# A change to a kernel

A Trainium2 kernel in raw Bass. Each change is traced through the code before it is run; then its result is given, and at the end why.

## The inputs

From the reference program:

~~~python
D_MODEL = 1024
BATCH = 1
SEQ = 512
DEPTH = 1
N_ATTN_HEADS = 8
HEAD_DIM = 64
ATTN_WIDTH = N_ATTN_HEADS * HEAD_DIM
N_CONV_GROUPS = 8
CONV_GROUP_DIM = 64
CONV_WIDTH = N_CONV_GROUPS * CONV_GROUP_DIM
CONV_KSIZE = 3
D_FF = 2816
Q_BLOCK = 128
N_SUBLAYERS = 3
N_MOD = 3
EPS = 1e-6
FFN_RES_WEIGHT = 0.5
MIX_IN_WIDTH = 3 * CONV_WIDTH + 3 * ATTN_WIDTH + 2 * D_MODEL
CHUNK = 64
PLE_DIM = 256
GMLP_GROUPS = 8
GMLP_GROUP_DIM = 128
GMLP_WIDTH = GMLP_GROUPS * GMLP_GROUP_DIM
GMLP_BLOCK = 128
FOX_HEADS = 16
FOX_HEAD_DIM = 64
FOX_WIDTH = FOX_HEADS * FOX_HEAD_DIM
CONV_WIDTH_2 = 3
N_BRANCH = 2
IN_COLS = 2 * GMLP_WIDTH + 3 * FOX_WIDTH + FOX_HEADS + N_BRANCH * D_MODEL
_drawn_inputs = setup_inputs
def setup_inputs(seed=0):
    out = dict(first_inputs(seed))
    for name, value in second_inputs(seed + 1).items():
        if name != "x":
            out[name + "_2"] = value
    return out
def setup_inputs(seed=0):
    import zlib
    import numpy as np
    out = dict(_drawn_inputs(seed))
    spreads = {}
    factors = {'norm1_g': 8.0,
     'norm2_g': 6.278,
     'b_merge': 8.0,
     'norm3_g': 45.82,
     'norm_mix_g_2': 4.313,
     'gmlp_ln_g_2': 8.0,
     'gmlp_ln_b_2': 8.0,
     'norm_ffn_g_2': 12.215,
     'conv_b_2': 12.459,
     'norm_ple_g_2': 200.0,
     'norm_final_g_2': 22.534,
     'gmlp_b_s_2': 3.014,
     'p_2': 8.0,
     'w_ple_2': 8.0,
     'w_ple_gate_2': 8.0}
    for name, (base, spread) in spreads.items():
        noise = np.random.default_rng([zlib.crc32(name.encode()), seed]).standard_normal(out[name].shape)
        drawn = base * np.exp(spread * noise) if base else spread * noise
        out[name] = __import__('jax').numpy.asarray(drawn.astype(out[name].dtype))
    for name, factor in factors.items():
        out[name] = (out[name] * factor).astype(out[name].dtype)
    return out
~~~

## The kernel

This version passes the check below. Parts that the changes do not touch are left out, as marked.

~~~python
from contextlib import ExitStack
import numpy as np
from concourse import mybir
ACT = mybir.ActivationFunctionType
ALU = mybir.AluOpType
F32 = mybir.dt.float32
F32R = mybir.dt.float32r
BF16 = mybir.dt.bfloat16
P = 128
T = 512
D = 1024
ND = D // P
NFF = 22
HALF = NFF // 2
NB = T // P
# ... lines 16 to 38 left out
class Queue:
# ... lines 40 to 43 left out
    def wait(self, *tokens):
        for sem, value in tokens:
            if self.seen.get(id(sem), 0) < value:
                self.seen[id(sem)] = value
                self.prog.append((None, sem.handle, value))
    def do(self, fn, sig=True):
        if not sig:
            self.prog.append((fn, None, 0))
            return None
        self.prog.append((fn, self.sem.handle, 1))
        return self.sem.bump(1)
    def dma(self, fn, sem):
        self.prog.append((fn, sem.handle, 16))
# ... lines 57 to 65 left out
class Tile:
    def __init__(self, name, hi, lo, tok_h, tok_l, slot):
        self.name, self.hi, self.lo = name, hi, lo
        self.tok_h, self.tok_l, self.slot = tok_h, tok_l, slot
class Pair:
    def __init__(self, hi, lo, n):
        self.hi, self.lo = hi, lo
        self.tok_h = [[None, None] for _ in range(n)]
        self.tok_l = [[None, None] for _ in range(n)]
# ... lines 75 to 81 stand in the diff
def block_kernel(nc, io):
    ctx = ExitStack()
    base = (nc.sbuf_base + 63) // 64 * 64
    def sb(name, shape, dt, at):
        return nc.alloc_sbuf_tensor_at(name, shape, dt, offset=base + at)
    def semaphore(name):
        return Sem(ctx.enter_context(nc.semaphore(name)))
    at = 0
    hres = sb("hres", [P, ND, T], F32, at); at += 16 * KB
# ... lines 91 to 136 left out
    def ar(name, shape, dt, kb):
        return sb(name, shape, dt, arena + int(kb * KB))
# ... lines 139 to 150 left out
    act_hi = ar("act_hi", [P, HALF, T], F32R, 0)
    act_lo = ar("act_lo", [P, HALF, T], F32R, 22)
    ff_s = [ar(f"ff_s{i}", [P, T], F32, 44 + 2 * i) for i in range(3)]
    ff_a = [ar(f"ff_a{i}", [P, T], F32, 50 + 2 * i) for i in range(3)]
    ff_c = [ar(f"ff_c{i}", [P, T], F32, 56 + 2 * i) for i in range(3)]
    qs_t = [[ar(f"qs{s}{p}", [P, T], F32R, 10 * s + 2 * p) for p in range(2)] for s in range(2)]
    ks_t = [[ar(f"ks{s}{p}", [P, T], F32R, 10 * s + 4 + 2 * p) for p in range(2)] for s in range(2)]
    kl_t = [ar(f"kl{s}", [P, T], F32R, 10 * s + 8) for s in range(2)]
    v_a = ar("v_a", [P, NB, T], F32, 20)
# ... lines 160 to 168 stand in the diff
    sg_a = [ar(f"sg_a{i}", [P, T], F32, 72 + 2 * i) for i in range(2)]
    sb_t = [ar(f"sb_t{i}", [P, 1536], F32, 56 + 6 * i) for i in range(2)]
    sp_hi = ar("sp_hi", [P, 1536], F32R, 68)
    sp_lo = ar("sp_lo", [P, 1536], F32R, 74)
    cv_v = ar("cv_v", [P, T + 2], F32, 80)
    cv_y = ar("cv_y", [P, T], F32, 82.5)
    v_b = [ar(f"v_b{i}", [P, NB, T], F32, (64, 20)[i]) for i in range(2)]
    ob_f = ar("ob_f", [P, ND, T], F32, 32)
# ... lines 177 to 200 left out
    bank = [ctx.enter_context(nc.psum_tensor(f"bank{i}", [P, T], F32)) for i in range(8)]
    bank_free = [[] for _ in range(8)]
# ... lines 203 to 206 left out
    pe = Queue(semaphore("s_pe"))
    act = Queue(semaphore("s_act"))
    dve = Queue(semaphore("s_dve"))
    pool = Queue(semaphore("s_pool"))
    def mm(out, lhsT, rhs, start, stop, sig=False):
        return pe.do(lambda e: e.matmul(out, lhsT, rhs, start=start, stop=stop, skip_group_check=True), sig)
    def tr(out, in_, sig=False):
        return pe.do(lambda e: e.transpose(out, in_, ident[:, :]), sig)
    def actv(out, in_, func, **kw):
        return act.do(lambda e: e.activation(out, in_, func, **kw))
    def tt(out, a, b, op, q=dve):
        return q.do(lambda e: e.tensor_tensor(out, a, b, op))
# ... lines 219 to 230 left out
    def table(i):
        act.do(lambda e: e.add_instruction(mybir.InstLoadActFuncSet(
            name=nc.get_next_instruction_name(), engine=mybir.EngineType.Activation, ins=[], outs=[],
            act_func_set_id=i)), sig=False)
# ... lines 235 to 239 left out
    def split_to(hi, lo, src, tok, free=(), q=dve):
        act.wait(tok, *free)
        th = actv(hi, src, ACT.Copy)
        q.wait(tok, th)
        tl = tt(lo, src, f32(hi), ALU.subtract, q)
        return th, tl
    stream = []
    raw_sem = [semaphore(f"s_raw{i}") for i in range(N_RAW + N_MORE)]
    raw_free = [[] for _ in range(N_RAW)]
# ... lines 249 to 253 left out
    split_free = [[] for _ in range(N_SPLIT)]
    st = {"load": 0, "prep": 0, "split": 0, "take": 0, "hold": 0}
    ready = []
    mod_tok = {}
    def weight(name, src, n=1024):
        stream.append(("w", name, src, n))
    def ada(col):
        stream.append(("a", col, io["w_ada"][col], D))
    def load_next():
# ... lines 263 to 265 left out
        _, _, src, n = stream[i]
# ... lines 267 to 271 left out
    def prep_next(q=dve):
        i = st["prep"]
        kind, name, _, n = stream[i]
        raw, tok, free = raw_slot(i)
        raw = raw[:, 0:n]
        if kind == "a":
# ... lines 278 to 280 left out
            t = dve.do(lambda e: e.tensor_tensor_reduce(raw, raw, cact[:, :], 1.0, bias, ALU.mult, ALU.add, dst))
            mod_tok[name] = t
            free[:] = [t]
        else:
            k = st["split"] % N_SPLIT
            st["split"] += 1
            hi, lo = w_hi[k][:, 0:n], w_lo[k][:, 0:n]
            th, tl = split_to(hi, lo, raw, tok, split_free[k], q)
            split_free[k] = None
            free[:] = [tl]
            ready.append(Tile(name, hi, lo, th, tl, k))
# ... lines 292 to 294 left out
    def pump():
        while st["prep"] < len(stream) and st["prep"] != st["hold"]:
            if stream[st["prep"]][0] == "w" and split_free[st["split"] % N_SPLIT] is None:
                return
            prep_next()
    def take(name):
        if st["take"] >= len(ready):
            pump()
        t = ready[st["take"]]
        st["take"] += 1
        assert t.name == name, (t.name, name)
        return t
    def release(tile, tok):
        split_free[tile.slot] = [tok]
    class Banks:
        def __init__(self, ids):
            self.ids, self.i = ids, 0
        def next(self):
            b = self.ids[self.i % len(self.ids)]
            self.i += 1
            return b
    def open_bank(b):
        pe.wait(*bank_free[b])
        bank_free[b] = None
    def one(b, piece, part, rhs, half, start, stop):
        kc, tile, col = piece
        c = FULL if half is None else HALVES[half]
        w = (tile.lo if part == 1 else tile.hi)[:, col:col + P]
        x = (rhs.lo if part == 2 else rhs.hi)[:, kc, c]
        toks = (rhs.tok_l if part == 2 else rhs.tok_h)[kc]
        pe.wait(tile.tok_l if part == 1 else tile.tok_h)
        pe.wait(*(toks if half is None else toks[half:half + 1]))
        return mm(bank[b][:, c], w, x, start, stop, sig=stop)
    def single(b, pieces, rhs, half=None, tail=0):
        open_bank(b)
        cut = len(pieces) - tail
        order = [(p, part) for part in (0, 1, 2) for p in pieces[:cut]]
        order += [(p, part) for part in (0, 1, 2) for p in pieces[cut:]]
        for j, (p, part) in enumerate(order):
            yield one(b, p, part, rhs, half, j == 0, j == len(order) - 1)
    class Outer:
        def __init__(self, outs, rhs):
            self.outs, self.rhs = outs, rhs
            for b, _ in outs:
                open_bank(b)
        def chunk(self, k, half=None):
            toks = []
            for b, pieces in self.outs:
                for part in (0, 2, 1):
                    start = k == 0 and part == 0 and half != 1
                    stop = k == len(pieces) - 1 and part == 1
                    t = one(b, pieces[k], part, self.rhs, half, start, stop)
                toks.append(t)
# ... lines 348 to 355 left out
    def dense(names, rhs, banks, evac):
        for i, name in names:
            t = take(name)
            b = banks.next()
            for tok in single(b, chunks(t), rhs):
                yield
            release(t, tok)
            evac(i, b, tok)
            pump()
    def natural(names, lhs, banks, evac):
        bs = [banks.next() for _ in range(NB)]
        for b in bs:
            open_bank(b)
        toks = [None] * NB
        for j, name in enumerate(names):
            tile = take(name)
            for x in range(2):
                k = 2 * j + x
                for i, b in enumerate(bs):
                    for part in (0, 2, 1):
                        w = (tile.lo if part == 2 else tile.hi)[:, T * x:T * (x + 1)]
                        a = (lhs.lo if part == 1 else lhs.hi)[:, k, P * i:P * (i + 1)]
                        pe.wait(tile.tok_l if part == 2 else tile.tok_h)
                        pe.wait(*(lhs.tok_l if part == 1 else lhs.tok_h)[k])
                        end = part == 1 and x == 1 and (i == NB - 1 or j == len(names) - 1)
                        t = mm(bank[b][:, :], a, w, k == 0 and part == 0, k == 2 * len(names) - 1 and part == 1,
                               sig=end)
                        if end:
                            toks[i] = t
                        yield
            release(tile, t)
            if j < len(names) - 1:
                pump()
        for i, (b, tok) in enumerate(zip(bs, toks)):
            evac(i, b, tok)
        pump()
    def drain(gen):
        for _ in gen:
            pass
    def weave(main, steps, per, skip=0):
        due = float(skip)
        alive = True
        for s in [[]] + steps:
            for f in s:
                f()
            while alive and due >= 1:
                due -= 1
                try:
                    next(main)
                except StopIteration:
                    alive = False
            due += per
        drain(main)
    h_tok = [[None, None] for _ in range(ND)]
# ... lines 410 to 412 left out
    def stat(d, half=None, fold=False, adder=pool):
        hs = (0, 1) if half is None else (half,)
        c = FULL if half is None else HALVES[half]
        if half is None and d == ND - 2 and adder is pool:
            pump()
# ... lines 418 to 436 left out
    def sums(half, fold=False):
# ... lines 438 to 445 left out
        for i in range(2):
            c = 256 * half + P * i
            for j, (tile, w, col) in enumerate(group):
                t = mm(out[:, 256 + col + i:257 + col + i], tile[:, c:c + P], w[:, :], i == 0 and j == 0, True,
                       sig=i == 1 and j == len(group) - 1)
# ... lines 451 to 466 left out
    def spread(half, col, toks, start):
        b = 6 + half
        pe.wait(id_tok, *toks)
        for i in range(2):
            w = col[:, 2 * half + i:2 * half + i + 1].to_broadcast([P, P])
            t = mm(bank[b][:, P * i:P * (i + 1)], w, ident[:, :], start and i == 0, True, sig=i == 1)
        return t
    class Normed:
# ... lines 475 to 485 left out
        def high(self, d):
# ... lines 487 to 489 left out
            self.tx = stt(x, hres[:, d, c], self.gain(d), bank[6 + self.half][:, 0:256], ALU.mult, ALU.mult)
            act.wait(self.tx, *self.free)
            dst = self.u.hi[:, d, c]
# ... lines 493 to 496 left out
            self.u.tok_h[d][self.half] = t
            if d == ND - 1:
                bank_free[6 + self.half] = [self.tx]
        def low(self, d):
            c, s = HALVES[self.half], d % 4
            x, hi = u0[s][:, :], f32(self.u.hi[:, d, c])
            dve.wait(self.u.tok_h[d][self.half], *self.free)
            if self.shift:
                t = stt(self.u.lo[:, d, c], x, self.shift(d), hi, ALU.add, ALU.subtract)
            else:
                t = tt(self.u.lo[:, d, c], x, hi, ALU.subtract)
            self.u.tok_l[d][self.half] = t
            u0_free[s] = [t]
    u0_free = [[] for _ in range(4)]
    u_free = [[], []]
    def last_halves(last, rhs, banks, evac, fold=False):
        table(SQRT)
        for d, pieces, _ in last:
            b = banks.next()
# ... lines 516 to 519 left out
        def all_second():
            for d, pieces, tiles in last:
                b = banks.next()
                for tok in single(b, pieces, rhs, 1):
                    yield
                ends.append((d, b, tok))
                for t in tiles:
                    release(t, tok)
        gen = all_second()
        total = sum(3 * len(p) for _, p, _ in last)
        def some(n):
            for _ in range(n):
                next(gen, None)
# ... lines 533 to 537 left out
        drain(gen)
        return it, ends
    def boundary(last, rhs, banks, evac, gain, shift, names, fold=False):
# ... lines 541 to 546 left out
        tiles = [take(x) for x in names]
        bs = [banks.next() for _ in tiles]
        a.need(2)
        p = Outer([(b, chunks(t)) for b, t in zip(bs, tiles)], u)
# ... lines 551 to 562 left out
        for k in range(ND):
            b.need(k)
            p.chunk(k, 1)
            if k == 2:
                pump()
        for t, tok in zip(tiles, p.toks):
            release(t, tok)
        return u, bs, p.toks
    s_free = [[] for _ in range(3)]
    a_free = [[] for _ in range(3)]
    c_free = [[] for _ in range(3)]
    act_free = [()]
    def swiglu(m, bg, tg, bu, tu, s):
# ... lines 576 to 579 left out
        t2 = tt(ff_a[s][:, :], ff_s[s][:, :], bank[bu][:, :], ALU.mult)
# ... lines 581 to 583 left out
    def conv_into(dst, b, tok, m):
# ... lines 585 to 587 left out
        for k in (1, 0):
            n = 2 - k
            dve.wait(t)
            t = stt(dst[:, n:T], bank[b][:, 0:T - n], w[k], dst[:, n:T], ALU.mult, ALU.add)
        bank_free[b] = [t]
        return t
    def convglu(m, bg, tg, bu, tu, s):
# ... lines 595 to 601 left out
        t2 = tt(ff_a[s][:, :], ff_s[s][:, :], ff_c[s][:, :], ALU.mult)
        s_free[s] = c_free[s] = [t2]
        return t2
    def ffn_tiles(tag, w_gu, w_dn, first=0, between=lambda: None):
        for h in range(2):
            for m in range(HALF * h, HALF * (h + 1)):
                if m >= first:
                    weight(f"{tag}g{m}", io[w_gu][m])
                    weight(f"{tag}u{m}", io[w_gu][NFF + m])
                between()
            for d in range(ND):
                weight(f"{tag}d{h}{d}a", io[w_dn][d, h, :, 0:768], 768)
                weight(f"{tag}d{h}{d}b", io[w_dn][d, h, :, 768:1408], 640)
                between()
    def ffn(tag, u, bs, toks, banks, glue, evac, also={}):
        for h in range(2):
            a = Pair(act_hi, act_lo, HALF)
            for i in range(HALF):
                m = HALF * h + i
                b2, t2 = list(bs[2 * m:2 * m + 2]), list(toks[2 * m:2 * m + 2])
                for x in "gu"[len(b2):]:
                    t = take(f"{tag}{x}{m}")
                    b = banks.next()
                    tok = finish(single(b, chunks(t), u))
                    release(t, tok)
                    b2.append(b)
                    t2.append(tok)
                s = m % 3
                t = glue(m, b2[0], t2[0], b2[1], t2[1], s)
                th, tl = split_to(act_hi[:, i, :], act_lo[:, i, :], ff_a[s][:, :], t, act_free[0])
                a.set(i, th, tl)
                a_free[s] = [th, tl]
                pump()
# ... lines 635 to 638 left out
            for d in range(ND):
                ta, tb = take(f"{tag}d{h}{d}a"), take(f"{tag}d{h}{d}b")
# ... lines 641 to 643 left out
                b = banks.next()
                tok = finish(single(b, pieces, a, tail=1 if d == 0 else 0))
                release(ta, tok)
                release(tb, tok)
                evac(h, d, b, tok)
                if h == 0 or d < ND - 2:
                    pump()
            act_free[0] = (tok,)
    def last_dense(names, rhs, banks, evac):
        tiles = [take(x) for x in names[:3]]
        bs = [banks.next() for _ in tiles]
        p = Outer([(b, chunks(t)) for b, t in zip(bs, tiles)], rhs)
        for k in range(ND):
            p.chunk(k)
        for i, (b, t, tok) in enumerate(zip(bs, tiles, p.toks)):
            release(t, tok)
            evac(i, b, tok)
        pump()
        drain(dense([(i, names[i]) for i in range(3, 6)], rhs, banks, evac))
        tiles = [take(x) for x in names[6:]]
        return [(6 + i, chunks(t), (t,)) for i, t in enumerate(tiles)]
    def residual(d, b, tok, half, col=None):
        c = FULL if half is None else HALVES[half]
        dve.wait(tok, *(h_tok[d] if half is None else h_tok[d][half:half + 1]))
        if col is None:
            t = tt(hres[:, d, c], bank[b][:, c], hres[:, d, c], ALU.add)
        else:
            t = stt(hres[:, d, c], bank[b][:, c], col, hres[:, d, c], ALU.mult, ALU.add)
# ... lines 672 to 676 left out
    def evac_queries(c, b, tok, scale):
# ... lines 678 to 683 left out
        for p in range(2):
            own, other = slice(64 * p, 64 * p + 64), slice(64 - 64 * p, 128 - 64 * p)
            t = stt(qs_t[s][p][other, :], bank[b][own, :], scale, f32(qs_t[s][p][own, :]), ALU.mult, ALU.subtract)
        bank_free[b] = [t]
        qk_tok["q", c] = t
    def evac_keys(c, b, tok):
# ... lines 690 to 695 left out
        for p in range(2):
            own = slice(64 * p, 64 * p + 64)
            t = tt(kl_t[s][own, :], bank[b][own, :], f32(ks_t[s][p][own, :]), ALU.subtract)
# ... lines 699 to 703 left out
    def score(out, c, p, queries, keys, keys_on_rows, start, stop=False, sig=False):
# ... lines 705 to 707 left out
        mm(out, *((k, q) if keys_on_rows else (q, k)), start, False)
        q, k = qs_t[s][p][own, queries], kl_t[s][own, keys]
        return mm(out, *((k, q) if keys_on_rows else (q, k)), False, stop, sig=sig)
# ... lines 711 to 718 left out
    weight("pt", io["pt"])
    weight("ple0", io["w_ple"][0])
    weight("ple1", io["w_ple"][1])
    st["hold"] = len(stream)
    first_outs = ("g0", "u0", "g1", "u1", "g2", "u2")
    for i, c in enumerate(first_cols):
        ada(c)
        if i in (1, 3, 5):
            for x in first_outs[i - 1:i + 1]:
                weight("1" + x, io["w_gu_1"][(NFF if x[0] == "u" else 0) + int(x[1])])
    ffn_tiles("1", "w_gu_1", "w_dn_1", first=3, between=some_ada)
    for j in (12, 16, 13, 17):
# ... lines 731 to 737 stand in the diff
    for j in range(4):
        weight(f"co{j}", io["w_co"][j])
    for j in range(4):
        weight(f"ao{j}", io["w_ao"][j])
    for j in range(32, 40):
        weight(f"m{j}", io["w_mix"][j])
    for j in range(ND):
        weight(f"wo{j}", io["w_o1"][j])
    assert not ada_left
# ... lines 747 to 756 stand in the diff
    for j in MIX2:
        weight(f"n{j}", io["w_in"][j])
    for j in range(8):
        weight(f"ng{j}", io["w_in_g"][j])
    for j in range(8):
        weight(f"ba{j}", io["w_ba"][j])
    for j in range(8):
        weight(f"bb{j}", io["w_bb"][j])
    for j in range(8, 16):
        weight(f"ng{j}", io["w_in_g"][j])
    for j in range(8):
        weight(f"xo{j}", io["w_o2"][j])
    ffn_tiles("3", "w_gu_3", "w_dn_3")
    for j in range(8):
        weight(f"pg{j}", io["w_pg"][j])
    in_sems = []
    def load(q, dst, src, *waits):
        q.wait(*waits)
        s = semaphore(f"s_in{len(in_sems)}")
        in_sems.append(s)
        return q.dma(lambda e: e.dma_start(dst, src), s)
    vec_tok = load(act, vecs[:, :], io["vecs"])
    load_next()
    load_next()
    for i in range(4):
        t = load(sp, hres[:, 2 * i:2 * i + 2, :], io["xt"][:, 2 * i:2 * i + 2, :])
        h_tok[2 * i] = [t, t]
        h_tok[2 * i + 1] = [t, t]
    c_tok = load(sp, cact[:, :], io["c"].to_broadcast([P, D]))
# ... lines 786 to 806 left out
    banks = Banks([0, 1, 2, 3, 4, 5])
# ... lines 808 to 811 left out
    tp, wt = take("pt"), [take("ple0")]
    pt = Pair(tp.hi.rearrange("p (k t) -> p k t", t=T), tp.lo.rearrange("p (k t) -> p k t", t=T), 2)
    for k in range(2):
        pt.set(k, tp.tok_h, tp.tok_l)
    ple_tok = []
    def embed(d):
        b = banks.next()
        w = wt[d // 4]
        tok = finish(single(b, chunks(w, 2, 256 * (d % 4)), pt))
        if d % 4 == 3:
            release(w, tok)
        if d == ND - 1:
            release(tp, tok)
        return d, b, tok
    def evac_embed(q, d, b, tok):
# ... lines 827 to 830 left out
        ple_tok.append(t)
# ... lines 832 to 840 left out
    wt.append(take("ple1"))
    dve.wait(c_tok, vec_tok)
    open_bank(7)
    pe.wait(set_tok, ssq_last[0][0])
    for i in range(NB):
        t = mm(bank[7][:, i:i + 1], ssq[0][:, P * i:P * (i + 1)], ones[:, :], i == 0, True, sig=i == NB - 1)
# ... lines 847 to 852 left out
    outs.append(embed(4))
    open_bank(6)
    pe.wait(id_tok, t)
    for i in range(NB):
        it = mm(bank[6][:, P * i:P * (i + 1)], inv[:, i:i + 1].to_broadcast([P, P]), ident[:, :], i == 0, True, sig=i == NB - 1)
# ... lines 858 to 860 left out
    def gain_of(s, d):
# ... lines 862 to 864 left out
        return stt(dst, mod[:, c:c + 1], 1.0, vec(f"norm{s + 1}_g", d), ALU.add, ALU.mult)
# ... lines 866 to 879 left out
    bs, groups = [], []
    N_DVE = 3
    def first_high(d):
# ... lines 883 to 885 left out
        tx = stt(x, hres[:, d, :], gmul[:, d:d + 1], bank[6][:, :], ALU.mult, ALU.mult)
# ... lines 887 to 893 left out
    def first_low(d, tx, th):
        x, hi = u0_full[d % 2][:, :], f32(u_hi[:, d, :])
        q = dve if d < N_DVE else pool
        q.wait(tx, th)
        if d < N_DVE:
            tl = stt(u_lo[:, d, :], x, shifts(0)(d), hi, ALU.add, ALU.subtract)
        else:
            tl = tt(u_lo[:, d, :], x, hi, ALU.subtract, pool)
        u.set(d, th, tl)
        uf[d % 2] = [tl]
    def first_group(g):
        tiles = [take("1" + x) for x in first_outs[2 * g:2 * g + 2]]
        b = [banks.next() for _ in tiles]
        bs.extend(b)
        groups.append((Outer([(i, chunks(t)) for i, t in zip(b, tiles)], u), tiles))
# ... lines 909 to 934 left out
    for p, tiles in groups:
        for t, tok in zip(tiles, p.toks):
            release(t, tok)
        toks += p.toks
    def gate_half(s, x):
# ... lines 940 to 942 left out
        t = ts(gres[:, ND * x:ND * (x + 1)], mod[:, c:c + ND], 0.5, None, ALU.mult)
# ... lines 944 to 957 left out
    def constant_loads():
        ct["ws"] = load(sp, ws_s[:, :, :], io["ws"], ple_st)
        ct["lnb"] = load(sp, lnb[:, :], io["ln_b"].to_broadcast([P, D]))
        ct["bs"] = load(sp, bs_row[:, :], io["b_s"])
        ct["bf"] = load(sp, b_f[:, :], io["b_f"])
# ... lines 963 to 972 left out
    def constant(x):
        b = 6 + x
        open_bank(b)
        pe.wait(ct["ws"], ct["lnb"], ct["bs"], set_tok)
        for i in range(4):
            g = 4 * x + i
            o = bank[b][:, P * i:P * (i + 1)]
            mm(o, lnb[:, P * g:P * (g + 1)], ws_s[:, g, :], i == 0, False)
            t = mm(o, one_row[:, :], bs_row[:, P * g:P * (g + 1)], False, True, sig=i == 3)
# ... lines 982 to 991 left out
    last, a = ffn("1", u, bs, toks, banks, swiglu, evac,
# ... lines 993 to 995 left out
    u, bs, toks = boundary(last, a, banks, evac_h, gains(1), shifts(1), ["m12", "m16", "m13", "m17"])
    for c in range(2):
        evac_queries(c, bs[2 * c], toks[2 * c], 0.125)
        evac_keys(c, bs[2 * c + 1], toks[2 * c + 1])
    pump()
# ... lines 1001 to 1006 left out
            else:
                dve.wait(tok)
                t = copy(dst(i), src)
            toks[i] = t
            bank_free[b] = [t]
        return evac
    v_tok = [None] * NB
    drain(natural([f"mv{k}" for k in range(4)], u, Banks([b for b in range(8) if b not in bs][:4]),
# ... lines 1015 to 1020 stand in the diff
        if x == 0:
            act.wait(tok, *cv["y_free"])
            cv["x"] = actv(cv_v[:, 2:T + 2], bank[b][:, :], ACT.Copy)
            bank_free[b] = [cv["x"]]
        elif x == 1:
            dve.wait(tok, cv["x"], pad_tok)
            t = tt(cv_v[:, 2:T + 2], cv_v[:, 2:T + 2], bank[b][:, :], ALU.mult)
            bank_free[b] = [t]
            act.wait(t, *cv["y_free"])
            t = actv(cv_y[:, :], cv_v[:, 2:T + 2], ACT.Copy, scale=vec("conv_w", 8 + c))
            for k in (1, 0):
                dve.wait(t)
                t = stt(cv_y[:, :], cv_v[:, k:k + T], vec("conv_w", 4 * k + c), cv_y[:, :], ALU.mult, ALU.add)
# ... lines 1034 to 1044 stand in the diff
        g_tok[i] = actv(ga_t[i][:, :], bank[b][:, :], ACT.Identity, bias=vec("b_merge", i))
        bank_free[b] = [g_tok[i]]
    banks = Banks([0, 1, 2, 3])
    A0, A1, A2, AO = 4, 5, 6, 7
    COL = {0: (A0, 0, 0), 1: (A1, 0, 512), 3: (A1, 384, 896), 2: (A2, 0, 1024)}
    GROUPS = ((A1, 512, 512, (1, 3)), (A2, 1024, 256, (2,)), (A0, 0, 512, (0,)))
    hd = {"t_free": [[], []], "p_free": []}
    oa = Pair(oa_hi, oa_lo, 4)
    scored = [0]
    def scores1(h):
        c, p = h // 2, h % 2
        x = sb_t[h % 2]
        z = {}
        for b, o, w, js in GROUPS:
            open_bank(b)
            for j in js:
                col = COL[j][1]
                z[b] = score(bank[b][:, col:col + T - P * j], c, p, slice(P * j, T), slice(P * j, P * (j + 1)),
                             True, j == js[0], True, sig=j == js[-1])
        if p:
            slot_free[c % 2] = [z[A0]]
            scored[0] = c + 1
        for b, o, w, js in GROUPS:
            dve.wait(z[b], *hd["t_free"][h % 2])
            z[b] = ts(x[:, o:o + w], bank[b][:, 0:w], 30.0, None, ALU.min)
        for b, o, w, js in GROUPS:
            act.wait(z[b])
            t = actv(x[:, o:o + w], x[:, o:o + w], ACT.Exp)
            act.wait(t)
            z[b] = actv(x[:, o:o + w], x[:, o:o + w], ACT.Ln, bias=ones[:, :])
        for b, o, w, js in GROUPS:
            dve.wait(z[b])
            t = tt(x[:, o:o + w], bank[b][:, 0:w], x[:, o:o + w], ALU.max)
            pool.wait(t)
            for j in js:
                y = x[:, COL[j][2]:COL[j][2] + P]
                z[j] = pool.do(lambda e, y=y: e.affine_select(y, y, [[1, P]], ALU.is_gt, 0.0, base=0,
                                                              channel_multiplier=-1))
        dve.wait(z[2], z[3])
        copy(x[:, 1280:1408], x[:, 1024:1152])
        z["s"] = tt(x[:, 1408:1536], x[:, 1152:1280], x[:, 896:1024], ALU.add)
        hd["sp"] = {}
        for o, w, toks in ((512, 512, (z[1], z[3])), (1024, 512, (z[2], z["s"])), (0, 512, (z[0],))):
            dve.wait(*toks)
            act.wait(*toks, *hd["p_free"])
            th = actv(sp_hi[:, o:o + w], x[:, o:o + w], ACT.Copy)
            dve.wait(th, *hd["p_free"])
            tl = tt(sp_lo[:, o:o + w], x[:, o:o + w], f32(sp_hi[:, o:o + w]), ALU.subtract)
            hd["sp"][o] = (th, tl)
        hd["s3"] = z[3]
    def sticks(h):
        x = sb_t[h % 2]
        pe.wait(cst_tok, mask1_tok, set_tok)
        def minus(b, to, w, o, m):
            for part in (0, 1):
                pe.wait(hd["sp"][o // 512 * 512][part])
                mm(bank[b][:, to:to + w], m[:, :], (sp_hi, sp_lo)[part][:, o:o + w], False, True)
        done = {}
        minus(A1, 0, 512, 512, negtri_r)
        minus(A1, 128, 256, 1280, negone_r)
        minus(A2, 0, 256, 1024, negtri_r)
        pe.wait(hd["s3"])
        mm(bank[A2][:, 128:256], negone[:, :], x[:, 896:1024], False, True)
        for j in (1, 3, 2):
            b, col, _ = COL[j]
            done[b] = mm(bank[b][:, col:col + P], ident_b[:, :], mask1_b[:, :], False, True, sig=j != 1)
        minus(A0, 0, 512, 0, negtri_r)
        minus(A0, 128, 384, 512, negone_r)
        minus(A0, 256, 256, 1280, negone_r)
        done[A0] = mm(bank[A0][:, 0:P], ident_b[:, :], mask1_b[:, :], False, True, sig=True)
        hd["p_free"] = [done[A0]]
        toks = {}
        for b, o, w, js in GROUPS:
            act.wait(done[b])
            t = actv(x[:, o:o + w], bank[b][:, 0:w], ACT.Exp)
            bank_free[b] = [t]
            for j in js:
                toks[j] = t
        hd["a", h] = toks
    def mix1(c):
        open_bank(AO)
        for j in range(NB):
            s, w = COL[j][2], T - P * j
            pe.wait(v_tok[j])
            for p in range(2):
                h = 2 * c + p
                pe.wait(hd["a", h][j])
                t = mm(bank[AO][64 * p:64 * p + 64, P * j:T], v_a[:, j, 64 * h:64 * h + 64], sb_t[p][:, s:s + w],
                       j == 0, j == NB - 1, sig=j == NB - 1 and p == 1)
        hd["t_free"] = [[t], [t]]
        dve.wait(t)
        oa_tok[c] = copy(oa_f[:, c, :], bank[AO][:, :])
# ... lines 1137 to 1148 stand in the diff
        elif j < 20:
            c = j % 4
            assert scored[0] > c - 2
            evac_queries(c, b, tok, 0.125) if j < 16 else evac_keys(c, b, tok)
# ... lines 1153 to 1163 stand in the diff
        g_tok[i] = actv(ga_t[i][:, :], ga_t[i][:, :], ACT.Sigmoid)
    def paired(names, rhs, banks, evac):
        for i, name in enumerate(names):
            t = take(name)
            for x in range(2):
                b = banks.next()
                tok = finish(single(b, chunks(t, 4, 512 * x), rhs, tail=1))
                if x:
                    release(t, tok)
                evac(2 * i + x, b, tok)
            pump()
    m_tok = [None] * ND
    def evac_ya(d, b, tok):
        dve.wait(tok, g_tok[d])
        m_tok[d] = tt(ga_t[d][:, :], bank[b][:, :], ga_t[d][:, :], ALU.mult)
# ... lines 1179 to 1184 left out
    def merging(gate, bias, y, m, merged):
        def evac(d, b, tok):
# ... lines 1187 to 1191 left out
            t = tt(gate[s][:, :], gate[s][:, :], y(d), ALU.mult)
            dve.wait(t, m_tok[d])
            t = tt(gate[s][:, :], gate[s][:, :], m(d), ALU.add)
            th, tl = split_to(merged.hi[:, d, :], merged.lo[:, d, :], gate[s][:, :], t)
            merged.set(d, th, tl)
            gate_free[s] = [th, tl]
# ... lines 1198 to 1201 left out
    paired([f"co{j}" for j in range(4)], yc, banks, evac_ya)
    paired([f"ao{j}" for j in range(4)], oa, banks, evac_yb)
    merged = Pair(ma_hi, ma_lo, ND)
    drain(dense([(j - 32, f"m{j}") for j in range(32, 40)], u, banks,
                merging(sg_a, lambda d: {"bias": vec("b_merge", 8 + d)}, lambda d: yb_t[:, d, :],
                        lambda d: ga_t[d][:, :], merged)))
    banks = Banks([0, 1, 2, 3, 4, 5])
# ... lines 1209 to 1214 left out
    u, bs, toks = boundary(last, merged, banks, evac_wo, gains(2), shifts(2), ["2g0", "2u0", "2g1", "2u1"])
    evac, evac_h = ff_evac(2, 1, fold=True)
    last, a = ffn("2", u, bs, toks, banks, swiglu, evac)
    t = tt(gfold[:, :], vecs[:, VEC["final_g"]:VEC["final_g"] + ND],
           vecs[:, VEC["norm_mix_g_2"]:VEC["norm_mix_g_2"] + ND], ALU.mult)
    dve.wait(t)
    u, bs, toks = boundary(last, a, banks, evac_h, lambda d: gfold[:, d:d + 1], None,
                           ["n16", "n24", "n17", "n25"], fold=True)
    its = []
    for h in range(2):
        open_bank(6 + h)
        its.append(spread(h, inv, [], True))
    vb_tok = [[None] * NB for _ in range(2)]
    slot_free[:] = [[], []]
    for c in range(2):
        evac_queries(c, bs[2 * c], toks[2 * c], -0.125)
        evac_keys(c, bs[2 * c + 1], toks[2 * c + 1])
    for h, it in enumerate(its):
        dve.wait(it)
        for d in range(ND):
            c = HALVES[h]
            h_tok[d][h] = stt(hres[:, d, c], hres[:, d, c], vec("final_g", d), bank[6 + h][:, 0:256],
# ... lines 1237 to 1242 stand in the diff
            act.wait(tok)
            zv_tok[i] = actv(zv[:, 4 * x:4 * x + 4, i, :], bank[b][:, :].rearrange("p (g c) -> p g c", c=P),
                             ACT.Gelu_apprx_tanh)
            bank_free[b] = [zv_tok[i]]
            o, s = bnst[:, i, 6 * x:6 * x + 6], zv[:, 4 * x:4 * x + 4, i, :]
            dve.wait(zv_tok[i])
            t = dve.do(lambda e: e.bn_stats(o, s))
            if x:
                dve.wait(t)
# ... lines 1252 to 1260 stand in the diff
    t = recip(bnrs[:, :], bnrt[:, :])
# ... lines 1262 to 1280 stand in the diff
    dve.wait(t)
    t = ts(f_x[:, :], f_x[:, :], -1.0, None, ALU.mult)
    dve.wait(t)
    t = ts(f_t[:, :], f_x[:, :], 30.0, None, ALU.min)
    act.wait(t)
    t = actv(f_t[:, :], f_t[:, :], ACT.Exp)
    act.wait(t)
    t = actv(f_t[:, :], f_t[:, :], ACT.Ln, bias=ones[0:16, :])
    dve.wait(t)
    t = tt(f_t[:, :], f_t[:, :], f_x[:, :], ALU.max)
    dve.wait(t)
    t = dve.do(lambda e: e.tensor_tensor_scan(f_c[:, :], ones[0:16, 0:1].to_broadcast([16, T]), f_t[:, :], 0.0,
                                              ALU.mult, ALU.subtract))
# ... lines 1294 to 1297 left out
    fx = {"c_free": [[] for _ in range(4)], "p_free": [[], []], "t_free": [[], []]}
# ... lines 1299 to 1305 left out
    def value_b(x, banks):
        return natural([f"nv{x}{k}" for k in range(4)], u, banks,
                       evac_rows(lambda i: v_b[x][:, i, :].rearrange("p (g c) -> p g c", c=P), vb_tok[x]))
    drain(value_b(0, Banks([0, 1, 2, 3])))
    drain(value_b(1, Banks([4, 5, 6, 7])))
    banks = Banks([0, 1, 2, 3])
# ... lines 1312 to 1315 left out
    def fox_scores(n):
# ... lines 1317 to 1320 left out
        open_bank(b)
        pe.wait(cst_tok, mask_tok)
        score(bank[b][:, 0:w], c, p, slice(P * i, w), slice(0, w), False, True)
        t = mm(bank[b][:, w - P:w], ident_b[:, :], mask_b[:, :], False, True, sig=True)
# ... lines 1325 to 1343 left out
        fx["e", n] = ts(pt, pt, icol, None, ALU.mult)
# ... lines 1345 to 1349 left out
    def fox_turn(n):
        i, p = n % 8 // 2, n % 2
        open_bank(T_B)
        pe.wait(fx["e", n], id_tok)
        for j in range(i + 1):
            t = tr(bank[T_B][:, P * j:P * (j + 1)], at_p[p][:, P * j:P * (j + 1)], sig=j == i)
# ... lines 1356 to 1361 left out
    def fox_mix(n):
        c, i = n // 8, n % 8 // 2
        v, vt = v_b[c // 4], vb_tok[c // 4]
        if i == 0:
            open_bank(O_B)
        for p in range(2):
            pe.wait(fx["t", n - 1 + p])
        for j in range(i + 1):
            pe.wait(vt[j])
            for p in range(2):
                f = P * (c % 4) + 64 * p
                t = mm(bank[O_B][64 * p:64 * p + 64, P * i:P * (i + 1)], v[:, j, f:f + 64],
                       at_pt[i % 2][p][:, j, :], i == 0 and j == 0, j == i, sig=j == i and p == 1)
# ... lines 1375 to 1381 left out
    for n in range(64 + 4):
        s = []
        if 2 <= n < 66:
            s.append(lambda n=n: fox_turn(n - 2))
        if n < 64:
            s.append(lambda n=n: fox_scores(n))
        if n >= 5 and n % 2:
            s.append(lambda n=n: fox_mix(n - 4))
        fox_steps.append(s)
    def evac_mix2(j, b, tok):
# ... lines 1392 to 1404 left out
        else:
            fx["held"].append(f)
    table(LOG_EXP)
    weave(dense([(j, f"n{j}") for j in MIX2], u, banks, evac_mix2), fox_steps, len(MIX2) * 24 / 68)
    ws_tok = load(pool, ws[:, :, :], io["ws"], *fx["t_free"][1])
# ... lines 1410 to 1422 left out
    banks8 = Banks([4, 5, 6, 7])
    gating_end = []
    def gating(g):
        b = banks8.next()
        open_bank(b)
        for i in range(NB):
            pe.wait(xh_tok[i], ws_tok)
            t = mm(bank[b][:, P * i:P * (i + 1)], zv[:, g, i, :], ws[:, g, :], i == 0, True, sig=i == NB - 1)
# ... lines 1431 to 1435 left out
        t2 = stt(dst, src, vec("gmlp_ln_g_2", g), ex, ALU.mult, ALU.add)
# ... lines 1437 to 1439 left out
        t2 = tt(tmp2[s][:, :], tmp2[s][:, :], zu[g][:, :], ALU.mult)
        th, tl = split_to(ga_hi[:, g, :], ga_lo[:, g, :], tmp2[s][:, :], t2, [t])
        ga.set(g, th, tl)
        tmp_free[s] = [th, tl]
    weave(dense([(j, f"ng{j}") for j in range(8)], u, banks, evac_gate2),
          [[lambda g=g: gating(g)] for g in range(ND)], 9, skip=24)
    banks = Banks([0, 1, 2, 3, 4, 5])
    m_tok = [None] * ND
    def evac_ba(d, b, tok):
        x = m2[:, d, :]
        dve.wait(tok, gate_tok[d])
        m_tok[d] = tt(x, bank[b][:, :], x, ALU.mult)
        bank_free[b] = [m_tok[d]]
    ob = Pair(ob_hi, ob_lo, ND)
    for c in range(ND):
        ob.set(c, *split_to(ob_hi[:, c, :], ob_lo[:, c, :], ob_f[:, c, :], ob_tok[c]))
    drain(dense([(j, f"ba{j}") for j in range(8)], ga, banks, evac_ba))
# ... lines 1457 to 1460 left out
    drain(dense([(j, f"bb{j}") for j in range(8)], ob, banks, evac_bb))
    merged = Pair(mb_hi, mb_lo, ND)
    gate_free = [[], []]
    drain(dense([(j - 8, f"ng{j}") for j in range(8, 16)], u, banks,
# ... lines 1465 to 1469 left out
    u, bs, toks = boundary(last, merged, banks, evac_xo, lambda d: vec("norm_ffn_g_2", d), None,
# ... lines 1471 to 1475 left out
    last, a = ffn("3", u, bs, toks, banks, convglu, evac_ff3)
    ple_tok = load(sp, ple[:, :, :], ple_d, ple_st, *a.tok_h[HALF - 1], *a.tok_l[HALF - 1])
    u, bs, toks = boundary(last, a, banks, lambda d, b, tok, half: evac_ff3(1, d, b, tok, half),
# ... lines 1479 to 1481 left out
    def evac_pg(d, b, tok, half=None):
# ... lines 1483 to 1491 left out
        t = tt(x, x, ple[:, d, c], ALU.mult)
        dve.wait(t, *[h_tok[d][h] for h in hs])
        t = tt(hres[:, d, c], hres[:, d, c], x, ALU.add)
# ... lines 1495 to 1497 left out
        later.append((d, half))
# ... lines 1499 to 1502 left out
    for i in range(4):
        evac_pg(i, bs[i], toks[i])
        if i == 0:
            pump()
# ... lines 1507 to 1510 left out
    last = [(d, chunks(take(f"pg{d}"))) for d in range(4, ND)]
    for d, pieces in last:
        b = banks.next()
# ... lines 1514 to 1519 left out
    def store(half, ds, q=dve):
        c = HALVES[half]
        for d in ds:
            if q is pool:
                pool.wait(inv_tok[half], hg_tok[d])
                t = tt(out_t[:, d, c], out_t[:, d, c], inv_s[half][:, :], ALU.mult, pool)
            else:
                dve.wait(inv_tok[half], h_tok[d][half])
                t = stt(out_t[:, d, c], hres[:, d, c], vec("norm_final_g_2", d), inv_s[half][:, :], ALU.mult, ALU.mult)
            if d % 2:
                o_tok.append(load(sp, io["out"][:, d - 1:d + 1, c], out_t[:, d - 1:d + 1, c], t))
    def inv_copy(half, it):
        dve.wait(it)
        inv_tok.append(copy(inv_s[half][:, :], bank[6 + half][:, 0:256]))
    ends = []
    for n, (d, pieces) in enumerate(last):
        b = banks.next()
        gen = single(b, pieces, u, 1)
        if n == 1:
            for _ in range(6):
                next(gen)
            it, _ = inverse(0, sums(0))
# ... lines 1542 to 1556 left out
    it, _ = inverse(1, sums(1))
# ... lines 1558 to 1561 left out
    with nc.Block() as block:
        @block.sync
        def _(e):
            sp.run(e)
        @block.tensor
        def _(e):
            pe.run(e)
        @block.vector
        def _(e):
            dve.run(e)
        @block.scalar
        def _(e):
            act.run(e)
        @block.gpsimd
        def _(e):
# ... lines 1577 to 1627 left out
def build(nc, shapes):
    io = {k: nc.dram_tensor(f"in_{k}_dram", s, F32, kind="ExternalInput").ap() for k, s in shapes.items()}
    io["out"] = nc.dram_tensor("out_0_dram", (P, ND, T), F32, kind="ExternalOutput").ap()
# ... lines 1631 to 1639 left out
~~~

## The check

Each version is built for the chip and then run in the instruction-level simulator with its race detector on. The run must end, and the outputs must be finite and agree with the reference within bounds. A version can fail by a data race, a semaphore race, a deadlock, NaN or inf, wrong values, a read of memory that it has not written, or a refusal by the build. The simulator fills memory that was never written with NaN and refuses most reads of bytes that still belong to an earlier tile.

## Change 1, to the kernel above

~~~diff
--- before.py
+++ after.py
@@ -75,7 +75,7 @@
     def set(self, k, th, tl):
         self.tok_h[k] = [th, th]
         self.tok_l[k] = [tl, tl]
-MIX1 = (8, 4, 0, 14, 18, 9, 5, 1, 15, 19, 10, 6, 2, 11, 7, 3, 24, 25)
+MIX1 = (8, 4, 0, 14, 18, 9, 5, 1, 15, 19, 10, 6, 2, 11, 7, 3, 24, 25, 26, 27, 28, 29)
 MIX2 = (4, 18, 26, 19, 27, 5, 20, 28, 21, 29, 22, 30, 0, 23, 31, 1, 2, 3, 6, 7)
 FULL = slice(0, T)
 HALVES = (slice(0, T // 2), slice(T // 2, T))
@@ -160,9 +160,10 @@
     oa_f = ar("oa_f", [P, 4, T], F32, 28)
     oa_hi = ar("oa_hi", [P, 4, T], F32R, 12)
     oa_lo = ar("oa_lo", [P, 4, T], F32R, 28)
-    yc_hi = ar("yc_hi", [P, 4, T], F32R, 36)
-    yc_lo = ar("yc_lo", [P, 4, T], F32R, 44)
-    ga_t = [ar(f"ga_t{d}", [P, T], F32, 52 + 2 * d if d < 2 else 2 * d - 4) for d in range(ND)]
+    yc_hi = ar("yc_hi", [P, 4, T], F32R, 0)
+    yc_lo = ar("yc_lo", [P, 4, T], F32R, 36)
+    yc_f = ar("yc_f", [P, 4, T], F32, 36)
+    ga_t = [ar(f"ga_t{d}", [P, T], F32, 44 + 2 * d if d < 6 else 2 * d - 4) for d in range(ND)]
     yb_t = ar("yb_t", [P, ND, T], F32, 56)
     ma_hi = ar("ma_hi", [P, ND, T], F32R, 12)
     ma_lo = ar("ma_lo", [P, ND, T], F32R, 28)
@@ -731,7 +732,7 @@
         weight(f"m{j}", io["w_mix"][j])
     for k in range(4):
         weight(f"mv{k}", io["w_mix_v"][k])
-    for j in MIX1 + (26, 27, 28, 29, 30, 31):
+    for j in MIX1 + (30, 31):
         weight(f"m{j}", io["w_mix"][j])
         if not 12 <= j < 20:
             some_ada()
@@ -747,10 +748,10 @@
     ffn_tiles("2", "w_gu_2", "w_dn_2")
     for j in (16, 24, 17, 25):
         weight(f"n{j}", io["w_in"][j])
+    weight("nf", io["w_f"], 128)
     for x in range(2):
         for k in range(4):
             weight(f"nz{x}{k}", io["w_in_z"][x, k])
-    weight("nf", io["w_f"], 128)
     for x in range(2):
         for k in range(4):
             weight(f"nv{x}{k}", io["w_in_v"][x, k])
@@ -1015,6 +1016,7 @@
                   evac_rows(lambda i: v_a[:, i, :].rearrange("p (g c) -> p g c", c=P), v_tok)))
     pad_tok = fill(dve, cv_v[:, 0:2], 0.0)
     yc = Pair(yc_hi, yc_lo, 4)
+    yc_tok = [None] * 4
     cv = {"y_free": []}
     def evac_conv(i, b, tok):
         c, x = divmod(i, 3)
@@ -1034,11 +1036,10 @@
             cv["y"] = t
         else:
             dve.wait(tok, cv["y"])
-            t = tt(cv_y[:, :], cv_y[:, :], bank[b][:, :], ALU.mult)
+            t = tt(yc_f[:, c, :], cv_y[:, :], bank[b][:, :], ALU.mult)
             bank_free[b] = [t]
-            th, tl = split_to(yc_hi[:, c, :], yc_lo[:, c, :], cv_y[:, :], t)
-            yc.set(c, th, tl)
-            cv["y_free"] = [th, tl]
+            yc_tok[c] = t
+            cv["y_free"] = [t]
     g_tok = [None] * 16
     def evac_ga(i, b, tok):
         act.wait(tok)
@@ -1137,12 +1138,15 @@
         bank_free[AO] = [oa_tok[c]]
     oa_tok = [None] * 4
     steps = []
+    MIX_AT, STICKS_AT = 0, 13
     for h in range(8):
-        s = [lambda h=h: scores1(h)]
+        s = [[] for _ in range(20)]
+        s[0].append(lambda h=h: scores1(h))
         if h and h % 2 == 0:
-            s.insert(0, lambda h=h: mix1(h // 2 - 1))
-        steps += [s, [], [], [lambda h=h: sticks(h)], []]
-    steps.append([lambda: mix1(3)])
+            s[MIX_AT].append(lambda h=h: mix1(h // 2 - 1))
+        s[STICKS_AT].append(lambda h=h: sticks(h))
+        steps += s
+    steps += [[]] * MIX_AT + [[lambda: mix1(3)]]
     def evac_mix1(j, b, tok):
         if j < 12:
             evac_conv(3 * (j % 4) + 2 - j // 4, b, tok)
@@ -1153,11 +1157,13 @@
         else:
             evac_ga(j - 24, b, tok)
     table(LOG_EXP)
-    weave(dense([(j, f"m{j}") for j in MIX1], u, banks, evac_mix1), steps, len(MIX1) * 24 / 41)
+    weave(dense([(j, f"m{j}") for j in MIX1], u, banks, evac_mix1), steps, len(MIX1) * 24 / len(steps))
+    for c in range(4):
+        yc.set(c, *split_to(yc_hi[:, c, :], yc_lo[:, c, :], yc_f[:, c, :], yc_tok[c]))
     for c in range(4):
         th, tl = split_to(oa_hi[:, c, :], oa_lo[:, c, :], oa_f[:, c, :], oa_tok[c])
         oa.set(c, th, tl)
-    drain(dense([(j, f"m{j}") for j in range(26, 32)], u, banks, evac_mix1))
+    drain(dense([(j, f"m{j}") for j in (30, 31)], u, banks, evac_mix1))
     banks = Banks([0, 1, 2, 3, 4, 5, 6, 7])
     for i in range(8):
         act.wait(g_tok[i])
@@ -1237,6 +1243,21 @@
                               ALU.mult, ALU.mult)
         bank_free[6 + h] = [h_tok[ND - 1][h]]
     pump()
+    rest = [b for b in banks.ids if b not in bs]
+    tf = take("nf")
+    b = rest[0]
+    open_bank(b)
+    n = 0
+    for part in (0, 1, 2):
+        for k in range(ND):
+            w = (tf.lo if part == 1 else tf.hi)[:, 16 * k:16 * k + 16]
+            x = (u.lo if part == 2 else u.hi)[:, k, :]
+            pe.wait(tf.tok_l if part == 1 else tf.tok_h)
+            t = mm(bank[b][0:16, :], w, x, n == 0, n == 23, sig=n == 23)
+            n += 1
+    release(tf, t)
+    pump()
+    f_end = t
     zv_tok = [None] * NB
     def evac_zv(x):
         def evac(i, b, tok):
@@ -1252,9 +1273,8 @@
                 o2, s2 = bnmv[:, i, :], bnst[:, i, :]
                 zv_tok[i] = dve.do(lambda e: e.bn_aggr(o2, s2))
         return evac
-    rest = [b for b in banks.ids if b not in bs]
     for x in range(2):
-        drain(natural([f"nz{x}{k}" for k in range(4)], u, Banks((rest + bs[:2], bs[2:] + [6, 7])[x]), evac_zv(x)))
+        drain(natural([f"nz{x}{k}" for k in range(4)], u, Banks((rest[1:] + bs[:3], bs[3:] + [6, 7] + rest[1:])[x]), evac_zv(x)))
     act.wait(*zv_tok)
     t = actv(bnrt[:, :].unsqueeze(2), bnmv[:, :, 1:2], ACT.Sqrt, bias=eps[:, :])
     dve.wait(t)
@@ -1262,19 +1282,7 @@
     dve.wait(t)
     xh_tok = [ts(zv[:, :, i, :], zv[:, :, i, :], bnmv[:, i, 0:1], bnrs[:, i:i + 1], ALU.subtract, ALU.mult)
               for i in range(NB)]
-    tf = take("nf")
-    b = banks.next()
-    open_bank(b)
-    n = 0
-    for part in (0, 1, 2):
-        for k in range(ND):
-            w = (tf.lo if part == 1 else tf.hi)[:, 16 * k:16 * k + 16]
-            x = (u.lo if part == 2 else u.hi)[:, k, :]
-            pe.wait(tf.tok_l if part == 1 else tf.tok_h)
-            t = mm(bank[b][0:16, :], w, x, n == 0, n == 23, sig=n == 23)
-            n += 1
-    release(tf, t)
-    pump()
+    t, b = f_end, rest[0]
     act.wait(t, ct["bf"])
     t = actv(f_x[:, :], bank[b][0:16, :], ACT.Identity, bias=b_f[:, :])
     bank_free[b] = [t]
~~~

### Trace

1. The hunks in order.
 - MIX1 gains 26..29, so it has 22 names.
 - yc_hi moves to arena 0..8 KiB and yc_lo to 36..44. A new yc_f sits on 36..44. ga_t[0..5] sit at 44..56, ga_t[6] at 8 and ga_t[7] at 10.
 - The weight stream now follows MIX1 + (30, 31).
 - "nf" moves before the "nz" weights.
 - yc_tok is new. `evac_conv` writes yc_f and postpones the split.
 - Head steps become 20 per head with MIX_AT = 0 and STICKS_AT = 13.
 - The weave rate uses len(steps). The yc splits move after the weave, and the drain covers 30 and 31.
 - The "nf" matmuls move before the zv work, on bank rest[0]. The zv bank lists change. The later code uses f_end and rest[0].

2. Stream order against takes. The weights are queued for `MIX1 + (30, 31)`. The dense calls take MIX1 and then (30, 31), so the `assert t.name == name` in `take` holds. The `some_ada` filter skips the same 14, 15, 18, 19 as before. "nf" is queued after n17/n25 and taken right after the boundary, before nz00. These agree.

3. Does yc_hi at 0..8 KiB overwrite live queries? qs_t/ks_t slot 0 cover 0..8 KiB and are read by PE only in `score`, called here from `scores1`. The splits come after the weave on the ACT queue. There `scores1(7)` has made ACT do `act.wait(z[b])` on a DVE token, and that DVE op waited for the PE score. So the last PE read (head 5 for slot 0, head 7 for slot 1) is before the ACT write. The same chain covers ga_t[6] over kl0 (8..10) and ga_t[7] over qs1 (10..12).

4. yc_f/yc_lo share 36..44. `split_to` has ACT read src into hi, DVE waits th, and `tt(lo, src, f32(hi), ALU.subtract, q)` then writes lo exactly over src, element for element at fp32 width. oa_f/oa_lo use the same pattern. The earlier owner of 36..44, act_lo, was read by matmuls that u depends on. ga_t[0..3] at 44..52 cover old ff_s and ff_a[0], whose readers also precede u. `cv["y_free"] = [t]` is the DVE multiply that reads cv_y, so the next ACT write of cv_v/cv_y is held. Closed.

5. Weave arithmetic. len(steps) = 8·20 + 0 + 1 = 161, so per = 528/161 ≈ 3.28. Name index 3 (m14, c = 2) is evacuated at the 97th `next`. `scores1(1)` stands at steps[20], after about 21·3.28 ≈ 68 nexts, so scored[0] = 1 > 0. m15 (index 8) is evacuated at next 217. `scores1(3)` at steps[60] comes after about 200 nexts, so 2 > 1. m19 is evacuated at 241, before `scores1(6)` at steps[120] (about 396). The asserts pass and the operands exist in time.

6. Bank reopening in the head loop. `scores1(h)` opens A1, A2 and A0. `sticks(h-1)`, at offset 13 of the previous 20 steps, sets their `bank_free`. AO is opened and freed within `mix1`. No None is unpacked.

7. Order of `mix1` against `scores1`. Before, the code did `s.insert(0, lambda h=h: mix1(h // 2 - 1))`, so for h = 2 the list was [mix1(0), scores1(2)]. Now `s[0].append(lambda h=h: scores1(h))` comes first and `s[MIX_AT].append(...)` with MIX_AT = 0 appends to the same list: [scores1(2), mix1(0)]. The weave runs `for f in s: f()` in that order. Does this matter to any buffer?

8. Following sb_t[0] by hand.
 - `scores1(0)` and `sticks(0)` leave head 0's weights in sb_t[0]: `t = actv(x[:, o:o + w], bank[b][:, 0:w], ACT.Exp)`. Head 1's are in sb_t[1].
 - `scores1(2)` has x = sb_t[2 % 2] = sb_t[0]. It does `dve.wait(z[b], *hd["t_free"][h % 2])` and then `ts(x[:, o:o + w], bank[b][:, 0:w], 30.0, None, ALU.min)`. At this moment `hd["t_free"]` is still [[], []], because `hd["t_free"] = [[t], [t]]` is set only in `mix1`, which has not been called. The only wait is for head 2's own scores.
 - `mix1(0)` then emits PE matmuls reading `sb_t[p][:, s:s + w]` with p = 0. Their waits are v_tok and `hd["a", 0][j]`, `hd["a", 1][j]`, the old exponentials, plus AO's bank.
 
9. Is there any other edge? PE runs head 2's scores, signals z, and goes on to mix1(0). DVE wakes on z and writes sb_t[0]. The DVE op waits on PE instructions that precede the mix1 matmuls, so it does not wait for them. No PE wait in mix1(0) names a DVE token of `scores1(2)`. The engines run in parallel and are tied only by semaphores, as the Trainium skill's big-picture page says. So the DVE write (and the ACT Exp/Ln writes after it) and the PE read of sb_t[0] are unordered. The columns overlap fully: the three `ts` cover 0..1279, and mix1 reads 0..511, 512..895, 896..1023 and 1024..1279.

10. The clash recurs: `scores1(4)` writes sb_t[0] before mix1(1) is emitted, with t_free holding mix1(0)'s token only; likewise `scores1(6)` and mix1(2). mix1(3) is the final step and is clean. On some schedules the result would also be wrong values.

11. Remaining places. For "nf": the moved matmuls do not wait on u tokens, but `p.chunk` in the boundary made PE wait for all of u's hi and lo halves earlier on its queue. For zv: with six ids and four in bs, rest has two; x = 0 uses rest[1] + bs[:3], x = 1 uses bs[3] + 6, 7 + rest[1], four banks each. rest[0] stays held until the Identity frees it. Nothing fails there. No deadlock appears, since each wait names an instruction emitted earlier.

12. Weighing. One fault is found: the swapped order lets DVE rewrite sb_t[0] for head 2 with nothing holding it behind mix1(0)'s read. The missing edge exists on every schedule, and a race detector is on. Wrong numbers would be a consequence. The forecast is a data race in the first attention block.

Verdict before the run: it fails with a data race (chance of passing: 3 in 100).

### Result

The version failed with a data race.

~~~text
RaceCondition: Single-core race (core 0)
WRITE(sb_t0_171) without proper synchronization with prior op READ(sb_t0_171) which is PE instruction #2181, but this WRITE is only synchronized with PE instructions through #2170.
Prior Instruction I-3574 :  PE Matmult out=[dt.float32@bank7_set+384:[[512, 64], [1, 128]]] in=[dt.float32@sb_t0_171_set+896:[[1536, 128], [1, 128]], dt.float32@v_a_151_set+1536:[[2048, 128], [1, 64]]] start_tensor_calc=False stop_tensor_calc=True tile_size=(128, 64) tile_position=(0, 0) 
Current Instruction I-12973 : DVE TensorScalarPtr wait:S[s_pe]>=110 out=[dt.float32@sb_t0_171_set+512:[[1536, 128], [1, 512]]] in=[dt.float32@bank5_set:[[512, 128], [1, 512]], 30] op0=AluOpType.min reverse0=False op1=AluOpType.bypass reverse1=False apply_transpose=False is_tensor_scalar_addr=False is_scalar_tensor_tensor=False is_tensor_tensor_scan=False negate_second_output=False  update:S[s_dve]++1
~~~

## Trying a fix

Steps 7 to 9 found this. PE #2181 is `mix1(0)`'s j = 3, p = 0 matmul, reading sb_t0 from column 896 into bank7. The DVE minimum of `scores1(2)` writes columns 512..1023 from bank5, waiting only for its scores, s_pe >= 110, which cover PE through #2170.

~~~diff
--- before.py
+++ after.py
@@ -1142,7 +1142,7 @@
     for h in range(8):
         s = [[] for _ in range(20)]
-        s[0].append(lambda h=h: scores1(h))
         if h and h % 2 == 0:
             s[MIX_AT].append(lambda h=h: mix1(h // 2 - 1))
+        s[0].append(lambda h=h: scores1(h))
         s[STICKS_AT].append(lambda h=h: sticks(h))
         steps += s
~~~

With MIX_AT = 0, each `mix1` again precedes the next even head's scores, so `hd["t_free"]` holds its token before sb_t[0] is rewritten; heads 4 and 6 are cured too. Its inputs exist, since `sticks` runs seven steps earlier, and the name counts stay unchanged. The remaining risk is a fault hidden behind the first race, in the moved arena tiles or the earlier "nf" matmuls; the trace found those ordered. Chance of passing: 90 in 100.

The patched version passed the check.

The run confirms that this order removes the race; the patched version was not run on a chip. It cures the fault, giving up only the emission of an even head's scores ahead of the mix. `MIX_AT` is still a trap: a value above 0 would put `mix1` after `scores1` again.

## Why change 1 failed

A guard such as `dve.wait(z[b], *hd["t_free"][h % 2])` uses the list as it stands when the call emits it, so the reader's token must be stored first. Before the change, `s.insert(0, ...)` ensured that. The rule comes from the code and from the Trainium skill's big-picture page: engines are ordered only by semaphores. A chip could therefore mix overwritten weights (not run).

The trace in hindsight. The forecast was right, and by the real cause. Steps 7 to 9 decided it. Recounted: 528/161 ≈ 3.28; evacuations at nexts 97, 217 and 241; the column ranges that `mix1` reads. All hold.

Step 5 is slightly off: `weave` runs the closures of steps[k] after about k·per nexts, not (k+1)·per. `scores1(1)`, `scores1(3)` and `scores1(6)` therefore come after about 65, 196 and 393 nexts, not 68, 200 and 396. Its conclusions stand.

The first message confirms the first clash only; the recurrences in step 10 follow from the code, and the run that failed did not get to them. The bank lists, the `yc_f` sharing and the moved "nf" work, closed in the trace, are unchanged in the patched version, which passed. Step 11's remark on `p.chunk` rests partly on left-out lines of `boundary`.

To carry over. When a schedule rewrite changes the order in which closures are emitted, check every wait list that one closure fills and another reads, such as `t_free`: emitted too early, the reader waits on an empty or older list.
